# A change to a kernel

A Trainium2 kernel in Tile for eight cores. Each change is traced through the code before it is run; then its result is given, and at the end why.

## The inputs

From the reference program:

~~~python
D_MODEL = 1024
BATCH = 1
SEQ = 512
DEPTH = 2
GRID_W = 64
CTX_LEN = 256
N_MIXERS = 2
EXPAND = 2
E_HY = EXPAND * D_MODEL
FILTER_EMB = 33
FILTER_WIDTH = 64
DECAY_TARGET = 1e-2
FAST_DECAY_PCT = 0.3
SLOW_DECAY_PCT = 1.5
MAX_DECAY = math.log(DECAY_TARGET) / FAST_DECAY_PCT
MIN_DECAY = math.log(DECAY_TARGET) / SLOW_DECAY_PCT
HEAD_DIM = 128
N_HEADS = (EXPAND * D_MODEL) // HEAD_DIM
N_KV = N_HEADS // 4
GROUP = N_HEADS // N_KV
QD = N_HEADS * HEAD_DIM
KVD = N_KV * HEAD_DIM
ROPE_AXIS_DIM = HEAD_DIM // 2
ROPE_THETA = 10000.0
Q_BLOCK = 128
EPS = 1e-6
kernel_name = "hybrid_hyena_gqa_prefix_dit"
_drawn_inputs = setup_float32
def setup_float32(seed: int = 0) -> dict:
    key = jax.random.key(0)
    ks = jax.random.split(key, 32)
    f32 = jnp.float32
    na = (DEPTH + 1) // 2
    nb = DEPTH // 2
    def nrm(k, shape, scale):
        return jax.random.normal(k, shape, f32) * scale
    return {
        "x": nrm(ks[0], (BATCH, SEQ, D_MODEL), 1.0),
        "c": nrm(ks[1], (BATCH, D_MODEL), 1.0),
        "ctx": nrm(ks[2], (BATCH, CTX_LEN, D_MODEL), 1.0),
        "c_ctx": nrm(ks[3], (D_MODEL,), 1.0),
        "norm_g": 1.0 + nrm(ks[4], (DEPTH, D_MODEL), 0.05),
        "ada_w": nrm(ks[5], (DEPTH, D_MODEL, 3 * D_MODEL), D_MODEL ** -0.5),
        "ada_b": nrm(ks[6], (DEPTH, 3 * D_MODEL), 0.02),
        "hy_w_in": nrm(ks[7], (na, D_MODEL, 4 * E_HY), D_MODEL ** -0.5),
        "hy_conv_w": nrm(ks[8], (na, 3, 3 * E_HY), 3 ** -0.5),
        "hy_conv_b": nrm(ks[9], (na, 3 * E_HY), 0.02),
        "hy_fw1": nrm(ks[10], (na, FILTER_EMB, FILTER_WIDTH), FILTER_EMB ** -0.5),
        "hy_fb1": nrm(ks[11], (na, FILTER_WIDTH), 0.02),
        "hy_fw2": nrm(ks[12], (na, FILTER_WIDTH, FILTER_WIDTH), FILTER_WIDTH ** -0.5),
        "hy_fb2": nrm(ks[13], (na, FILTER_WIDTH), 0.02),
        "hy_fw3": nrm(ks[14], (na, FILTER_WIDTH, FILTER_WIDTH), FILTER_WIDTH ** -0.5),
        "hy_fb3": nrm(ks[15], (na, FILTER_WIDTH), 0.02),
        "hy_fw4": nrm(ks[16], (na, FILTER_WIDTH, 2 * E_HY), FILTER_WIDTH ** -0.5),
        "hy_freq": 1.0 + nrm(ks[17], (na, FILTER_WIDTH), 0.05),
        "hy_d": nrm(ks[18], (na, E_HY), 0.5),
        "hy_w_out": nrm(ks[19], (na, E_HY, D_MODEL), E_HY ** -0.5),
        "at_w_in": nrm(ks[20], (nb, D_MODEL, 2 * QD + 2 * KVD), D_MODEL ** -0.5),
        "at_q_g": 1.0 + nrm(ks[21], (nb, HEAD_DIM), 0.05),
        "at_k_g": 1.0 + nrm(ks[22], (nb, HEAD_DIM), 0.05),
        "at_w_out": nrm(ks[23], (nb, QD, D_MODEL), QD ** -0.5),
    }
def setup_float32(seed=0):
    import zlib
    import numpy as np
    out = dict(_drawn_inputs(seed))
    spreads = {}
    factors = {'ctx': 3.006,
     'hy_conv_b': 4.311,
     'hy_fb1': 8.0,
     'hy_fb2': 8.0,
     'hy_fb3': 8.0,
     'hy_freq': 8.0,
     'at_q_g': 8.0,
     'at_k_g': 8.0}
    for name, (base, spread) in spreads.items():
        noise = np.random.default_rng([zlib.crc32(name.encode()), seed]).standard_normal(out[name].shape)
        drawn = base * np.exp(spread * noise) if base else spread * noise
        out[name] = __import__('jax').numpy.asarray(drawn.astype(out[name].dtype))
    for name, factor in factors.items():
        out[name] = (out[name] * factor).astype(out[name].dtype)
    return out
def setup_inputs():
    return {k: jnp.asarray(v).astype(jnp.bfloat16) for k, v in setup_float32(0).items()}
~~~

## The kernel

This version passes the check below. Parts that the changes do not touch are left out, as marked.

~~~python
import math
import numpy as np
import ml_dtypes
import concourse.bass as bass
from concourse import mybir
F32 = mybir.dt.float32
BF16 = mybir.dt.bfloat16
FP16 = mybir.dt.float16
ALU = mybir.AluOpType
AF = mybir.ActivationFunctionType
AX = mybir.AxisListType
GROUPS = [list(range(8))]
EPS = 1e-6
LENS = {"l": 512, "c": 256}
OWN = {"l": 64, "c": 32}
MAGIC = 12582912.0
TWO_PI = 6.283185
def input_shard_spec():
    a8 = ("core_a", "core_b", "hbm")
    return {
        "x": (None, a8, None),
        "ctx": (None, a8, None),
        "c": (None, a8),
        "c_ctx": (a8,),
        "ada_w": (None, a8, None),
    }
def _time_order(L):
    return np.concatenate([np.arange(0, L, 2), np.arange(1, L, 2)])
def _freq_order(L):
    lo = np.arange(L // 2)
    return np.concatenate([lo, L - 1 - lo])
def _consts():
# ... lines 33 to 37 left out
    for L in (512, 256):
# ... lines 39 to 45 left out
        mm = np.arange(L // 2) + 0.5
# ... lines 47 to 50 left out
        tl = np.linspace(0.0, 1.0, L, dtype=np.float32).astype(f8)
        dec.append(np.exp(-tl[t][:, None] * deltas[None]).reshape(L // 128, 128, 2048).transpose(1, 0, 2))
        ang = 2.0 * np.pi * np.arange(L) / L
        fr = np.linspace(1e-4, 15, 16, dtype=np.float32).astype(f8)
        z = np.concatenate([tl[:, None], np.cos(np.outer(ang, fr)), -np.sin(np.outer(ang, fr))], 1)
        zt.append(z[t].T)
    f16 = np.float16
    for i, L in ((0, 512), (2, 256)):
# ... lines 59 to 68 left out
    col = np.tile(np.arange(64), 8)
# ... lines 70 to 76 left out
def kernel(tc, ins, outs):
    nc = tc.nc
    K = _consts()
# ... lines 80 to 82 left out
    SYNC = mybir.DependencyInfo(mybir.DependencyClass.Sync, mybir.DependencyReason.DATA)
    from contextlib import ExitStack
    with ExitStack() as st:
# ... lines 86 to 92 left out
        def S(shape, dt, name):
            return sb.tile(shape, dt, name=name)
        def T(shape, dt, name):
            return cur_pool[0].tile(shape, dt, name=name)
        cnt = [0]
        def uniq(p):
            cnt[0] += 1
            return "%s%d" % (p, cnt[0])
        def W(shape, dt, tag, bufs=2):
            return cur_pool[0].tile(shape, dt, name=uniq(tag), tag=tag, bufs=bufs)
        def V16(tag, bufs=1):
            return W([128, 1024], FP16, tag, bufs)
        def V3(tag, a, b, bufs=1):
            return V16(tag, bufs)[:, 0:a * b].rearrange("p (a b) -> p a b", a=a)
        def PMM():
            return pp[0].tile([128, 512], F32, name=uniq("mm"), tag="mm", bufs=nmm[0])
        def PBIG():
            return pp[0].tile([128, 2, 512], F32, name=uniq("big"), tag="big", bufs=2)
        def PTP(dt=FP16):
            return pp[0].tile([128, 1024], dt, name=uniq("tp"), tag="tp", bufs=2)
        ET = mybir.EngineType
        st.enter_context(tc.manual_schedule(engines={ET.PE, ET.DVE, ET.Activation, ET.Pool, ET.SP}))
        def gather(every, mine, pattern, kw):
            with tc.collective(replica_groups=GROUPS, shared_outs=[every], sems=1) as cc:
                (recv,) = cc.sems
                inc = cc.remote_dma_broadcast_einops(every, mine, remote_sem=recv, **{kw: pattern})
                cc.wait_inc(recv, inc, acquire=[every])
        bq = []
        depth = [3]
        def bulk(out, in_, after=None):
            i = nc.sync.dma_start(out=out, in_=in_)
            d = depth[0]
            if len(bq) >= d:
                tc.add_manual_dep(i.ins, bq[-d].ins.name, SYNC, reason="pace loads")
            if after is not None:
                tc.add_manual_dep(i.ins, after.ins.name, SYNC, reason="pace loads")
            bq.append(i)
            return i
        warm = S([128, 4], F32, "warm")
        nc.vector.memset(warm[:], 0.0)
        xt = S([96, 1024], BF16, "xt")
        crow = T([2, 128], BF16, "crow")
# ... lines 135 to 144 left out
        NG, NB = 0, 16
        win = {}
        def load_win(seg, after=None):
            t = T([128, 8, 256], BF16, "win%d" % seg)
            bulk(t[:], ins["hy_w_in"][0, :, bass.ds(pid * 256 + seg * 2048, 256)].rearrange("(k p) n -> p k n", p=128), after)
            win[seg] = t
        nc.sync.dma_start(out=xt[0:64, :], in_=ins["x"][0, :, :])
        nc.scalar.dma_start(out=xt[64:96, :], in_=ins["ctx"][0, :, :])
# ... lines 153 to 155 left out
        nc.sync.dma_start(out=z2, in_=dram["z2"][:, :])
        nc.scalar.activation(out=warm[:, 0:2], in_=warm[:, 2:4], func=AF.Silu)
        nc.scalar.dma_start(out=crow[0:1, :], in_=ins["c"][:, :])
        nc.scalar.dma_start(out=crow[1:2, :], in_=ins["c_ctx"][:].unsqueeze(0))
# ... lines 160 to 168 left out
        NW, NV, ND = 0, 18, 24
# ... lines 170 to 189 left out
        def keep_warm(n):
            ps = PMM()
            for _ in range(n):
                nc.tensor.matmul(ps[:, 0:256], lhsT=zeros[:, 0:128], rhs=zeros[:], start=True, stop=True)
        def rsqrt(out, ss, n, p, w, name):
            v = S([128, w], F32, "v" + name)
            nc.vector.tensor_scalar(out=v[0:p, :], in0=ss, scalar1=1.0 / n, scalar2=EPS, op0=ALU.mult, op1=ALU.add)
            nc.gpsimd.tensor_tensor(out=out, in0=v[0:p, :], in1=mhalf[0:p, 0:w], op=ALU.pow)
        junk = S([128, 128], BF16, "junk")
        junk0 = W([128, 1536], FP16, "am", 1)[:, 0:1024]
        ss0 = S([96, 1], F32, "ss0")
        nc.scalar.activation(out=junk0[0:96, :], in_=xt[:], func=AF.Square, accum_out=ss0[:])
        nc.scalar.dma_start(out=fw1[:], in_=ins["hy_fw1"][0:1, :, :].to_broadcast([2, 33, 64]))
        nc.scalar.dma_start(out=rowsA[0:16, :], in_=ins["norm_g"][:, :].rearrange("i (k p) -> (i k) p", p=128))
# ... lines 204 to 206 left out
        dg0 = T([96, 96], FP16, "dg0")
        nc.vector.tensor_scalar(out=dg0[:], in0=id16[0:96, 0:96], scalar1=r0[:], scalar2=None, op0=ALU.mult)
        sc = S([128, 2], FP16, "sc")
        tp = PTP(BF16)
        nc.tensor.transpose(tp[:, 0:2], crow[:], idb[0:2, 0:2])
        nc.scalar.activation(out=sc[:], in_=tp[:, 0:2], func=AF.Silu)
        own = {}
        HO = {"l": (0, 64), "c": (64, 96)}
        pso = [PMM() for _ in range(3)]
        for k in range(8):
            nc.tensor.matmul(pso[k // 4][:, 64 * (k % 4):64 * (k % 4) + 64], lhsT=xt[0:64, 128 * k:128 * k + 128], rhs=dg0[0:64, 0:64], start=True, stop=True)
# ... lines 218 to 227 left out
        def hsl(s, k):
            if s == "l":
                return xl[k // 4][:, :, (k % 4) * 64:(k % 4) * 64 + 64]
            return xc[:, :, k * 32:k * 32 + 32]
# ... lines 232 to 234 left out
        def ada_mm(i):
            ps = PMM()
            for m in range(24):
                nc.tensor.matmul(ps[:, 2 * m:2 * m + 2], lhsT=adaw[i][:, 128 * m:128 * m + 128], rhs=sc[:], start=True, stop=True)
            return nc.scalar.copy(part[i][:], ps[:, 0:48])
        gb = [S([128, 8], F32, "adagb%d" % i) for i in range(2)]
        def ada_pre(i):
            nc.vector.scalar_tensor_tensor(out=gb[i][:], in0=colsA[:, NB + 24 * i + 8:NB + 24 * i + 16], scalar=1.0, in1=colsA[:, NG + 8 * i:NG + 8 * i + 8], op0=ALU.add, op1=ALU.mult)
        def ada_fin(i):
            ev = evs[i][:].rearrange("p r f -> p f r")
            md = S([128, 24, 2], F32, "adam%d" % i)
            mf = md[:].rearrange("p m v -> p (m v)")
            g = S([128, 8, 2], F32, "adag%d" % i)
            nc.vector.tensor_reduce(out=mf[:, 0:32], in_=ev[:, 0:32, :], axis=AX.X, op=ALU.add)
            nc.vector.tensor_tensor(out=g[:], in0=md[:, 8:16, :], in1=colsA[:, NG + 8 * i:NG + 8 * i + 8].unsqueeze(2).to_broadcast([128, 8, 2]), op=ALU.mult)
            nc.vector.tensor_tensor(out=md[:, 0:8, :], in0=md[:, 0:8, :], in1=colsA[:, NB + 24 * i:NB + 24 * i + 8].unsqueeze(2).to_broadcast([128, 8, 2]), op=ALU.add)
            nc.vector.tensor_tensor(out=g[:], in0=g[:], in1=gb[i][:].unsqueeze(2).to_broadcast([128, 8, 2]), op=ALU.add)
            return g, md
        def ada_gate(i, md):
            ev = evs[i][:].rearrange("p r f -> p f r")
            mf = md[:].rearrange("p m v -> p (m v)")
            nc.vector.tensor_reduce(out=mf[:, 32:48], in_=ev[:, 32:48, :], axis=AX.X, op=ALU.add)
            nc.vector.tensor_tensor(out=md[:, 16:24, :], in0=md[:, 16:24, :], in1=colsA[:, NB + 24 * i + 16:NB + 24 * i + 24].unsqueeze(2).to_broadcast([128, 8, 2]), op=ALU.add)
        part0 = ada_mm(0)
        with tc.collective(replica_groups=GROUPS, shared_outs=[evs[0][:], xl[0][:], xl[1][:], xc[:]], sems=4) as cc:
            ag = [(evs[0][:], part[0][:]), (xl[0][:], own["l"][0]), (xl[1][:], own["l"][1]), (xc[:], own["c"])]
            incs = [cc.remote_dma_broadcast_einops(o, i, remote_sem=s, repeat="R p f -> S p R f") for (o, i), s in zip(ag, cc.sems)]
            for (o, i), s, inc in zip(ag, cc.sems, incs):
                cc.wait_inc(s, inc, acquire=[o])
        def xt_turn():
            tp = PTP(BF16)
            for k in range(8):
                nc.tensor.transpose(tp[:, 96 * k:96 * k + 96], xt[:, 128 * k:128 * k + 128], idb[0:96, 0:96])
            return tp
# ... lines 269 to 272 left out
        for hf in range(2):
            nc.vector.tensor_scalar(out=bd1[:, 64 * hf:64 * hf + 64], in0=fw1[:], scalar1=z2[:, 384 + hf:385 + hf], scalar2=None, op0=ALU.mult)
        frq = T([128, 4], F32, "frq")
        nc.vector.tensor_scalar(out=frq[:, 0:1], in0=colsF[:, 0:1], scalar1=1.0 / (2.0 * math.pi), scalar2=None, op0=ALU.mult)
        nc.vector.tensor_tensor(out=frq[:, 1:4], in0=frq[:, 0:1].to_broadcast([128, 3]), in1=colsF[:, 1:4], op=ALU.mult)
        def fill_a():
            nc.vector.tensor_copy(out=colsA[:], in_=tpA[:, 0:64])
        fills = {0: (fill_a, lambda: ada_pre(0))}
        def sin_layer(ps, i, out):
            fa, fb = fills.get(i, (lambda: None, lambda: None))
            r = W([128, 384], F32, "sr", 1)
            m = W([128, 384], F32, "sm", 1)
            nc.vector.tensor_scalar(out=r[:], in0=ps, scalar1=frq[:, 0:1], scalar2=frq[:, i + 1:i + 2], op0=ALU.mult, op1=ALU.add)
            fa()
            nc.vector.tensor_scalar(out=m[:], in0=r[:], scalar1=MAGIC, scalar2=MAGIC, op0=ALU.add, op1=ALU.subtract)
            fb()
            nc.vector.tensor_tensor(out=r[:], in0=r[:], in1=m[:], op=ALU.subtract)
            nc.scalar.activation(out=m[:] if out is None else out, in_=r[:], func=AF.Sin, scale=TWO_PI)
            return m
        def mlp_mm(i, cur):
            ps = PMM()
            nc.tensor.matmul(ps[:, 0:384], lhsT=bd1[:] if i == 0 else bd23[:, i - 1, :], rhs=z2[:, 0:384] if i == 0 else cur[:], start=True, stop=True)
            return ps
        def mlp_act(i, ps):
            if i < 2:
                return sin_layer(ps[:, 0:384], i, None)
            sin_layer(ps[:, 0:384], i, h3[:])
            nc.vector.tensor_copy(out=hz[0:64, 0:1], in_=h3[0:64, 0:1])
            nc.vector.tensor_copy(out=hz[64:128, 0:1], in_=h3[64:128, 128:129])
        ps_l0 = mlp_mm(0, None)
        for hf in range(2):
            nc.vector.tensor_copy(out=bd23[64 * hf:64 * hf + 64, :, 64 * hf:64 * hf + 64], in_=fw23[64 * hf:64 * hf + 64, :, :])
# ... lines 305 to 321 left out
        VEC = {"l": 0, "c": 1}
# ... lines 323 to 335 left out
        for q in range(2):
            bulk(adaw[1][:, 1536 * q:1536 * q + 1536], ins["ada_w"][1, :, 1536 * q:1536 * q + 1536])
        wout = [S([128, 16, 1024], BF16, "wout0"), None]
        def load_wout(i, name, after=None):
            v = ins[name][0, :, :].rearrange("(r h p) d -> p h r d", p=128, h=2)
            w = wout[i][:].rearrange("p (r h) d -> p h r d", h=2)
            for h in range(2):
                for q in range(4):
                    bulk(w[:, h, 2 * q:2 * q + 2, :], v[:, h, 2 * q:2 * q + 2, :], after)
# ... lines 345 to 348 left out
        def load_qkv(after):
            depth[0] = 2
            bulk(wqkv[:, :, 0:256], aw[:, :, bass.ds(pid * 256, 256)], after)
            bulk(wqkv[:, :, 256:384], aw[:, :, bass.ds(kvp * 128 + 2048, 128)])
            bulk(wqkv[:, :, 384:512], aw[:, :, bass.ds(kvp * 128 + 2560, 128)])
            bulk(wz[:], aw[:, :, bass.ds(pid * 256 + 3072, 256)])
        def modulate(s):
            v_ = VEC[s]
            for k in range(8):
                sc1, sc2 = gsc0[:, k, v_:v_ + 1], md0[:, k, v_:v_ + 1]
                if s == "c":
                    nc.gpsimd.tensor_scalar(out=hsl(s, k), in0=hsl(s, k), scalar1=sc1, scalar2=sc2, op0=ALU.mult, op1=ALU.add)
                elif k not in (2, 6):
                    nc.vector.tensor_scalar(out=hsl(s, k), in0=hsl(s, k), scalar1=sc1, scalar2=sc2, op0=ALU.mult, op1=ALU.add)
                else:
                    nc.scalar.activation(out=hsl(s, k), in_=hsl(s, k), func=AF.Identity, scale=sc1, bias=sc2)
        SD = W([128, 3072], FP16, "sd", 1)[:].rearrange("p (t a b) -> p t a b", t=6, a=2)
        AM = W([128, 1536], FP16, "am", 1)[:].rearrange("p (t b) -> p t b", t=6)
        def filter_taps(tiles):
            out = []
            for t in tiles:
# ... lines 370 to 373 left out
                ps = pp[0].tile([128, 512], F32, name=uniq("tf"), tag="tp", bufs=2)
# ... lines 375 to 378 left out
            return out
        def filter_decay(tp_):
            for t, ps in tp_:
                nc.vector.tensor_tensor(out=SD[:, t, :, :], in0=ps[:].rearrange("p (a b) -> p a b", a=2),
                                        in1=dect[:, t, :].unsqueeze(1).to_broadcast([128, 2, 256]), op=ALU.mult)
        def filter_abs(tiles):
            for t in tiles:
                ab = W([128, 2, 256], FP16, "ab")
                nc.scalar.activation(out=ab[:], in_=SD[:, t, :, :], func=AF.Abs)
                nc.vector.tensor_tensor(out=AM[:, t, :], in0=ab[:, 0, :], in1=ab[:, 1, :], op=ALU.max)
        FOFF = {"l": 0, "c": 2048}
        NOFF = {"l": 2560, "c": 3584}
        SPEC = {}
        UD = {}
        def spectrum(s, fls=None):
            L = LENS[s]
            nk, nl = L // 128, L // 256
            t0 = 0 if s == "l" else 4
            if s not in SPEC:
                SPEC[s] = [T([128, nl, 2, 256], BF16, "Kr" + s), T([128, nl, 2, 256], BF16, "Ki" + s)]
            hk = nk // 2
            for fl in (range(nl) if fls is None else fls):
                for cs in range(2):
                    ps = PMM()
                    base = FOFF[s] + cs * nk * (L // 2)
                    nbase = NOFF[s] + cs * hk * (L // 2)
                    for hi in range(2):
                        for kt in range(nk):
                            if hi == 1 and (kt >= hk) == (cs == 0):
                                c0 = nbase + (kt % hk) * (L // 2) + fl * 128
                            else:
                                c0 = base + kt * (L // 2) + fl * 128
                            nc.tensor.matmul(ps[:, 256 * hi:256 * hi + 256], lhsT=filt[:, c0:c0 + 128], rhs=SD[:, t0 + kt, cs, :],
                                             start=(kt == 0), stop=(kt == nk - 1))
                    nc.scalar.copy(SPEC[s][cs][:, fl, :, :].rearrange("p a b -> p (a b)"), ps[:])
        def l1norm(s):
            L = LENS[s]
            nk = L // 128
            t0 = 0 if s == "l" else 4
            ps = PMM()
            for h in range(2):
                for kk in range(nk):
                    nc.tensor.matmul(ps[:, h:h + 1], lhsT=AM[:, t0 + kk, 128 * h:128 * h + 128], rhs=ones16[:, 0:1],
                                     start=(kk == 0), stop=(kk == nk - 1))
            il = T([128, 4], F32, "il" + s)
            nc.vector.tensor_scalar(out=il[:, 2:4], in0=ps[:, 0:2], scalar1=float(L) / 64.0, scalar2=None, op0=ALU.mult)
            nc.vector.reciprocal(il[:, 0:2], il[:, 2:4])
            dl = T([128, 2], F32, "dl" + s)
            nc.vector.scalar_tensor_tensor(out=dl[:], in0=il[:, 2:4], scalar=0.5, in1=colsB[:, ND:ND + 2], op0=ALU.mult, op1=ALU.mult)
            dd = T([128, 2, 128], FP16, "dd" + s)
            for h in range(2):
                nc.vector.tensor_scalar(out=dd[:, h, :], in0=id16, scalar1=dl[:, h:h + 1], scalar2=None, op0=ALU.mult)
            UD[s] = dd
            SPEC[s].append(il)
        def proj(s, seg, h):
            L = LENS[s]
            ps = PMM()
            for k in range(8):
                nc.tensor.matmul(ps[:, 0:L], lhsT=win[seg][:, k, 128 * h:128 * h + 128], rhs=hsl(s, k), start=(k == 0), stop=(k == 7))
            return ps
        def half(tag, L, bufs):
            return W([128, 512], FP16, tag, bufs)[:, 0:L]
        def conv_c(s, seg, ps2):
            L = LENS[s]
            o = [half("cv", L, 4) for _ in range(2)]
            for h in range(2):
                b = colsB[:, NV + 2 * seg + h:NV + 2 * seg + h + 1]
                nc.scalar.activation(out=o[h], in_=ps2[h][:, 0:L], func=AF.Identity, bias=b, scale=colsB[:, NW + 6 + 2 * seg + h:NW + 6 + 2 * seg + h + 1])
            return o
        def conv_s(s, seg, ps2, o):
            L = LENS[s]
            wc = [[colsB[:, NW + 6 * j + 2 * seg + h:NW + 6 * j + 2 * seg + h + 1] for j in range(3)] for h in range(2)]
            for h in range(2):
                nc.vector.scalar_tensor_tensor(out=o[h][:, 1:L], in0=ps2[h][:, 0:L - 1], scalar=wc[h][0], in1=o[h][:, 1:L], op0=ALU.mult, op1=ALU.add)
            for h in range(2):
                nc.vector.scalar_tensor_tensor(out=o[h][:, 0:L - 1], in0=ps2[h][:, 1:L], scalar=wc[h][2], in1=o[h][:, 0:L - 1], op0=ALU.mult, op1=ALU.add)
            return o
        def conv(s, seg, ps2):
            return conv_s(s, seg, ps2, conv_c(s, seg, ps2))
        HY = {}
        def make_u(s, x1, vv):
            L = LENS[s]
            H = L // 2
            u = [half("u", L, 2) for h in range(2)]
            eo = [half("eo", L, 2).rearrange("p (e t) -> p e t", e=2) for h in range(2)]
            for h in range(2):
                nc.vector.tensor_tensor(out=u[h], in0=x1[h], in1=vv[h], op=ALU.mult)
            for h in range(2):
                rev = u[h][:, 0:H][:, ::-1]
                nc.vector.tensor_tensor(out=eo[h][:, 0, :], in0=u[h][:, H:L], in1=rev, op=ALU.add)
                nc.vector.tensor_tensor(out=eo[h][:, 1, :], in0=u[h][:, H:L], in1=rev, op=ALU.subtract)
            HY[s] = [eo, eo]
        def turn_u(s):
            L = LENS[s]
            nm = L // 256
            eo = HY[s][1]
            eoT_ = V16("eoT")
            eoT = eoT_[:, 0:nm * 512].rearrange("p (e m c) -> p e m c", e=2, m=nm)
            tp = PTP()
            for h in range(2):
                for e in range(2):
                    for m in range(nm):
                        j = ((e * nm + m) * 2 + h) * 128
                        nc.tensor.transpose(tp[:, j:j + 128], eo[h][:, e, 128 * m:128 * m + 128], id16)
            nc.scalar.copy(eoT_[:, 0:nm * 512], tp[:, 0:nm * 512])
            HY[s][1] = eoT
        def gate_z(s, zb):
            L = LENS[s]
            sz = [half("sz", L, 2) for h in range(2)]
            for h in range(2):
                nc.scalar.activation(out=sz[h], in_=zb[h][:, 0:L], func=AF.Silu)
            return sz
        def gate_c(s, seg, ps2):
            L = LENS[s]
            o = [half("cx", L, 2) for _ in range(2)]
            for h in range(2):
                wc = [colsB[:, NW + 6 * j + 2 * seg + h:NW + 6 * j + 2 * seg + h + 1] for j in range(3)]
                b = colsB[:, NV + 2 * seg + h:NV + 2 * seg + h + 1]
                nc.scalar.activation(out=o[h], in_=ps2[h][:, 0:L], func=AF.Identity, bias=b, scale=wc[1])
                if h == 1 and s == "l":
                    continue
                ta = half("ta", L, 2)
                tb = half("ta", L, 2)
                nc.scalar.activation(out=ta[:, 1:L], in_=ps2[h][:, 0:L - 1], func=AF.Copy, scale=wc[0])
                nc.scalar.activation(out=tb[:, 0:L - 1], in_=ps2[h][:, 1:L], func=AF.Copy, scale=wc[2])
                nc.gpsimd.tensor_tensor(out=o[h][:, 1:L], in0=o[h][:, 1:L], in1=ta[:, 1:L], op=ALU.add)
                nc.gpsimd.tensor_tensor(out=o[h][:, 0:L - 1], in0=o[h][:, 0:L - 1], in1=tb[:, 0:L - 1], op=ALU.add)
            return o
        def gate_s(s, seg, ps2, o):
            L = LENS[s]
            wc = [colsB[:, NW + 6 * j + 2 * seg + 1:NW + 6 * j + 2 * seg + 2] for j in range(3)]
            nc.vector.scalar_tensor_tensor(out=o[1][:, 1:L], in0=ps2[1][:, 0:L - 1], scalar=wc[0], in1=o[1][:, 1:L], op0=ALU.mult, op1=ALU.add)
            nc.vector.scalar_tensor_tensor(out=o[1][:, 0:L - 1], in0=ps2[1][:, 1:L], scalar=wc[2], in1=o[1][:, 0:L - 1], op0=ALU.mult, op1=ALU.add)
        def gate(s, x0, sz):
            L = LENS[s]
            x0g = [half("x0g", L, 2) for h in range(2)]
            for h in range(2):
                nc.vector.tensor_tensor(out=x0g[h], in0=x0[h], in1=sz[h], op=ALU.mult)
            HY[s].append(x0g)
        def fft_fwd(s):
            L = LENS[s]
            nf, nm = L // 128, L // 256
            eoT = HY[s][1]
            Kr, Ki = SPEC[s][:2]
            fo = FOFF[s]
            Y = T([128, nf, 2, 256], BF16, "Y" + s)
            def fin_y(f, m1, m2):
                nc.vector.tensor_tensor(out=Y[:, f, 0, :], in0=m1[:, 0, :], in1=m2[:, 0, :], op=ALU.subtract)
                nc.vector.tensor_tensor(out=Y[:, f, 1, :], in0=m1[:, 1, :], in1=m2[:, 1, :], op=ALU.add)
            for f in range(nf):
                ps = PMM()
                for e in range(2):
                    for m in range(nm):
                        c0 = fo + e * nm * L + m * L + f * 128
                        nc.tensor.matmul(ps[:, 256 * e:256 * e + 256], lhsT=fwd[:, c0:c0 + 128], rhs=eoT[:, e, m, :], start=(m == 0), stop=(m == nm - 1))
                U = W([128, 2, 256], BF16, "U")
                nc.scalar.copy(U[:].rearrange("p a b -> p (a b)"), ps[:])
                m1 = W([128, 2, 256], BF16, "m1")
                m2 = W([128, 2, 256], BF16, "m2")
                nc.vector.tensor_tensor(out=m1[:], in0=U[:], in1=Kr[:, f % (nf // 2), f // (nf // 2), :].unsqueeze(1).to_broadcast([128, 2, 256]), op=ALU.mult)
                nc.vector.tensor_tensor(out=m2[:], in0=U[:, ::-1, :], in1=Ki[:, f % (nf // 2), f // (nf // 2), :].unsqueeze(1).to_broadcast([128, 2, 256]), op=ALU.mult)
                if f:
                    fin_y(f - 1, *mm_)
                mm_ = (m1, m2)
            fin_y(nf - 1, *mm_)
            HY[s].append(Y)
        def fft_out(s):
            L = LENS[s]
            HY[s].append([S([128, L], FP16, "g_%d%s" % (h, s)) for h in range(2)])
        def fft_inv(s, h):
            L = LENS[s]
            H = L // 2
            nf = L // 128
            eo, _, Y, x0g, g = HY[s]
            il = SPEC[s][2]
            fo = FOFF[s]
            ps = PMM()
            for e in range(2):
                for f in range(nf):
                    c0 = fo + e * nf * H + f * H
                    nc.tensor.matmul(ps[:, e * H:e * H + H], lhsT=Y[:, f, e, 128 * h:128 * h + 128], rhs=inv[:, c0:c0 + H], start=(e == 0 and f == 0), stop=False)
            nc.tensor.matmul(ps[:, 0:L], lhsT=UD[s][:, h, :], rhs=eo[h].rearrange("p e t -> p (e t)"), start=False, stop=True)
            ys = W([128, 512], FP16, "ys")
            nc.scalar.activation(out=ys[:, 0:L], in_=ps[:, 0:L], func=AF.Identity, scale=il[:, h:h + 1])
            yy = W([128, 512], FP16, "yy")
            nc.vector.tensor_tensor(out=yy[:, H:L], in0=ys[:, 0:H], in1=ys[:, H:L], op=ALU.add)
            nc.vector.tensor_tensor(out=yy[:, 0:H][:, ::-1], in0=ys[:, 0:H], in1=ys[:, H:L], op=ALU.subtract)
            HY[s + "_last"] = nc.vector.tensor_tensor(out=g[h][:], in0=yy[:, 0:L], in1=x0g[h], op=ALU.mult)
            return g
        def a2a_half(g, s, name):
            ev = S([128, 8, OWN[s]], FP16, name)
            gather(ev[:], g, "R p (S t) -> S p R t", "rearrange")
            return ev
        def out_half(ps, gA, w, s, h, ks=(0, 8)):
            n = OWN[s]
            for k in range(*ks):
                for r in range(8):
                    nc.tensor.matmul(ps[k // 4][:, (k % 4) * n:(k % 4) * n + n], lhsT=w[:, 2 * r + h, 128 * k:128 * k + 128], rhs=gA[:, r, :],
                                     start=(h == 0 and k % 4 == 0 and r == 0), stop=(h == 1 and k % 4 == 3 and r == 7))
        def res_tile(n):
            return sb.tile([128, 8, 64], FP16, name=uniq("res"), tag="res", bufs=2)[:, :, 0:n]
        def residual(ps, md, s, base, out):
            n = OWN[s]
            v_ = VEC[s]
            y = res_tile(n)
            for q in range(2):
                nc.vector.tensor_tensor(out=y[:, 4 * q:4 * q + 4, :], in0=ps[q][:, 0:4 * n].rearrange("p (k t) -> p k t", k=4), in1=md[:, 16 + 4 * q:20 + 4 * q, v_:v_ + 1].to_broadcast([128, 4, n]), op=ALU.mult)
            for q in range(2):
                nc.vector.tensor_tensor(out=out[:, 4 * q:4 * q + 4, :], in0=y[:, 4 * q:4 * q + 4, :], in1=base[:, 4 * q:4 * q + 4, :], op=ALU.add)
        X1 = {}
        def layer1_x(s, ps):
            n = OWN[s]
            o, e = HO[s]
            x1 = S([128, 8, n], FP16, "x1" + s)
            residual(ps, md0, s, xT[:, :, o:e], x1[:])
            sq = S([128, 8, n], BF16, "sq" + s)
            for q in range(2):
                nc.scalar.activation(out=sq[:, 4 * q:4 * q + 4, :], in_=x1[:, 4 * q:4 * q + 4, :], func=AF.Square)
            X1[s] = [x1, sq]
        def layer1_rms(s):
            n = OWN[s]
            v_ = VEC[s]
            x1, sq = X1[s]
            p2 = PMM()
            for k in range(8):
                nc.tensor.matmul(p2[0:n, 0:1], lhsT=sq[:, k, :], rhs=ones16[:, 0:1], start=(k == 0), stop=(k == 7))
            r = S([64, 1], F32, "r1" + s)
            rsqrt(r[0:n, :], p2[0:n, 0:1], 1024, n, 1, "n1" + s)
            return r, p2
        def layer1_xg(s):
            n = OWN[s]
            v_ = VEC[s]
            x1, sq = X1[s]
            xg = res_tile(n)
            nc.vector.tensor_tensor(out=xg, in0=x1[:], in1=gsc1[:, :, v_:v_ + 1].to_broadcast([128, 8, n]), op=ALU.mult)
            return xg
        def layer1_norm(s, r, p2, xg):
            n = OWN[s]
            v_ = VEC[s]
            dg = S([64, 64], FP16, "dg" + s)
            nc.vector.tensor_scalar(out=dg[0:n, 0:n], in0=id16[0:n, 0:n], scalar1=r[0:n, :], scalar2=None, op0=ALU.mult)
            p3 = p2[:, 64:128]
            nc.tensor.matmul(p3[:, 0:n], lhsT=ones16[0:n, :], rhs=dg[0:n, 0:n], start=True, stop=True)
            ho = [S([128, 4, n], FP16, "ho%d%s" % (q, s)) for q in range(2)]
            for q in range(2):
                nc.vector.tensor_tensor(out=ho[q][:], in0=xg[:, 4 * q:4 * q + 4, :], in1=p3[:, 0:n].unsqueeze(1).to_broadcast([128, 4, n]), op=ALU.mult)
            for q in range(2):
                X1[s + "_last"] = nc.vector.tensor_tensor(out=ho[q][:], in0=ho[q][:], in1=sh1[:, 4 * q:4 * q + 4, v_:v_ + 1].to_broadcast([128, 4, n]), op=ALU.add)
            ev = [S([128, 4, 8 * n], FP16, "h1%d%s" % (q, s)) for q in range(2)]
            with tc.collective(replica_groups=GROUPS, shared_outs=[ev[0][:], ev[1][:]], sems=2) as cc:
                inc = [cc.remote_dma_broadcast_einops(ev[q][:], ho[q][:], remote_sem=cc.sems[q], repeat="R p k t -> S p k (R t)") for q in range(2)]
                for q in range(2):
                    cc.wait_inc(cc.sems[q], inc[q], acquire=[ev[q][:]])
            return ev
        def proj2(s, seg):
            return [proj(s, seg, h) for h in range(2)]
        modulate("l")
        b1 = [PMM(), PMM()]
        for kh in range(2):
            for h in range(2):
                for k in range(4 * kh, 4 * kh + 4):
                    nc.tensor.matmul(b1[h][:], lhsT=win[1][:, k, 128 * h:128 * h + 128], rhs=hsl("l", k), start=(k == 0), stop=(k == 7))
        cur = mlp_act(1, ps_l1)
        nc.scalar.activation(out=w4c[:, 0, :], in_=w4[:, 1, :], func=AF.Copy, scale=-1.0)
        nc.scalar.copy(w4c[:, 1, :], w4[:, 1, :])
        modulate("c")
        tp = PTP(BF16)
        nc.tensor.transpose(tp[:, 0:26], rowsB[:], idb[0:26, 0:26])
        colsB = T([128, 26], F32, "colsB")
        nc.vector.tensor_copy(out=colsB[:], in_=tp[:, 0:26])
        ps_l2 = mlp_mm(2, cur)
        b2 = proj2("l", 2)
        x1_ = conv_c("l", 1, b1)
        mlp_act(2, ps_l2)
        conv_s("l", 1, b1, x1_)
        vv_ = conv_c("l", 2, b2)
        tf = filter_taps(range(2))
        filter_decay(tf)
        b0 = [proj("l", 0, 0)]
        conv_s("l", 2, b2, vv_)
        filter_abs(range(2))
        tf = filter_taps(range(2, 4))
        filter_decay(tf)
        b0.append(proj("l", 0, 1))
        x0_ = gate_c("l", 0, b0)
        make_u("l", x1_, vv_)
        spectrum("l", [0])
        turn_u("l")
        gate_s("l", 0, b0, x0_)
        filter_abs(range(2, 4))
        spectrum("l", [1])
        fft_fwd("l")
        b3 = proj2("l", 3)
        l1norm("l")
        sz = gate_z("l", b3)
        gate("l", x0_, sz)
        ada_gate(0, md0)
        ada_mm(1)
        gains = S([128, 2, 2, 128], FP16, "gains")
        sc_ = 128.0 ** -0.5
        nc.scalar.activation(out=gains[:, 0, 0, :], in_=gq[:, 0, :], func=AF.Copy, scale=sc_)
        nc.scalar.copy(gains[:, 0, 1, :], gq[:, 1, :])
        for hv in range(2):
            nc.scalar.copy(gains[:, 1, :, :].rearrange("p g (a b c) -> p g a b c", a=2, b=2)[:, :, :, hv, :],
                           gains[:, 0, :, :].rearrange("p g (a b c) -> p g a b c", a=2, b=2)[:, :, :, 1 - hv, :])
        gather(evs[1][:], part[1][:], "R p f -> S p R f", "repeat")
        fft_out("l")
        fft_inv("l", 0)
        gl = fft_inv("l", 1)
        load_qkv(HY["l_last"])
        gAl = [S([128, 8, 64], FP16, "gA%dl" % h) for h in range(2)]
        with tc.collective(replica_groups=GROUPS, shared_outs=[gAl[0][:], gAl[1][:]], sems=2) as cc:
            inc = [cc.remote_dma_broadcast_einops(gAl[h][:], gl[h][:], remote_sem=cc.sems[h], rearrange="R p (S t) -> S p R t") for h in range(2)]
            for h in range(2):
                cc.wait_inc(cc.sems[h], inc[h], acquire=[gAl[h][:]])
        tabs = S([128, 2, 4, 3, 128], FP16, "tabs")
        rope = rope_[:].rearrange("p (a t d) -> p a t d", a=2, t=4)
        for a in range(2):
            for hh in range(3):
                gi = 0 if hh < 2 else 1
                nc.gpsimd.tensor_tensor(out=tabs[:, a, :, hh, :], in0=rope[:, a, :, :],
                                        in1=gains[:, a, gi, :].unsqueeze(1).to_broadcast([128, 4, 128]), op=ALU.mult)
        bc1 = proj2("c", 1)
        cx1 = conv("c", 1, bc1)
        bc2 = proj2("c", 2)
        cvv = conv_c("c", 2, bc2)
        tf = filter_taps(range(4, 6))
        ada_pre(1)
        gsc1, md1 = ada_fin(1)
        ada_gate(1, md1)
        sh1 = S([128, 8, 2], FP16, "sh1")
        nc.vector.tensor_copy(out=sh1[:], in_=md1[:, 0:8, :])
        conv_s("c", 2, bc2, cvv)
        make_u("c", cx1, cvv)
        ps = [PMM(), PMM()]
        out_half(ps, gAl[0], wout[0], "l", 0)
        out_half(ps, gAl[1], wout[0], "l", 1)
        layer1_x("l", ps)
        bc0 = [proj("c", 0, 0)]
        rl = layer1_rms("l")
        xgl = layer1_xg("l")
        bc0.append(proj("c", 0, 1))
        h1l = layer1_norm("l", *rl, xgl)
        filter_decay(tf)
        filter_abs(range(4, 6))
        turn_u("c")
        spectrum("c")
        fft_fwd("c")
        bc3 = proj2("c", 3)
        cx0 = gate_c("c", 0, bc0)
        csz = gate_z("c", bc3)
        l1norm("c")
        gate("c", cx0, csz)
        fft_out("c")
        for h in range(2):
            gc = fft_inv("c", h)
        gAc = [S([128, 8, 32], FP16, "gA%dc" % h) for h in range(2)]
        with tc.collective(replica_groups=GROUPS, shared_outs=[gAc[0][:], gAc[1][:]], sems=2) as cc:
            inc = [cc.remote_dma_broadcast_einops(gAc[h][:], gc[h][:], remote_sem=cc.sems[h], rearrange="R p (S t) -> S p R t") for h in range(2)]
            for h in range(2):
                cc.wait_inc(cc.sems[h], inc[h], acquire=[gAc[h][:]])
        est.close()
        pst.close()
        pp[0] = st.enter_context(tc.psum_pool(name="psB", bufs=1, reuse_waits="tile"))
        nmm[0] = 2
        cur_pool[0] = st.enter_context(tc.sbuf_pool(name="late", bufs=1, reuse_waits="tile"))
        wout[1] = T([128, 16, 1024], BF16, "wout1")
        qT = T([128, 2, 512], FP16, "qT")
        kT = T([128, 768], FP16, "kT")
        V = T([128, 6, 128], FP16, "V")
        rq = T([128, 6, 4], F32, "rq")
        ssq = T([128, 6, 4], F32, "ssq")
        vsq = T([128, 6, 4], F32, "vsq")
        def head_rsqrt(t, a, b):
            nc.vector.tensor_scalar(out=vsq[:, t, a:b], in0=ssq[:, t, a:b], scalar1=1.0 / 128, scalar2=EPS, op0=ALU.mult, op1=ALU.add)
            nc.gpsimd.tensor_tensor(out=rq[:, t, a:b], in0=vsq[:, t, a:b], in1=mhalf[:, a:b], op=ALU.pow)
        def qkv_mm(tt, ps=None, ks=(0, 8)):
            if ps is None:
                ps = PMM() if tt % 2 == 0 else PBIG()[:, 0, :]
            for k in range(*ks):
                nc.tensor.matmul(ps[:], lhsT=h1l[k // 4][:, k % 4, 128 * tt:128 * tt + 128], rhs=wqkv[:, k, :], start=(k == 0), stop=(k == 7))
            return ps
        def qkv_ev(tt, ps):
            for hh in range(3):
                nc.scalar.activation(out=junk[:, 0:128], in_=ps[:, 128 * hh:128 * hh + 128], func=AF.Square, accum_out=ssq[:, tt, hh:hh + 1])
            p16 = W([128, 3, 128], FP16, "p16")
            nc.scalar.copy(p16[:].rearrange("p a b -> p (a b)"), ps[:, 0:384])
            nc.scalar.copy(V[:, tt, :], ps[:, 384:512])
            return p16
        def qkv_rope(tt, p16):
            head_rsqrt(tt, 0, 3)
            t1 = W([128, 3, 128], FP16, "t1")
            t2 = W([128, 3, 128], FP16, "t2")
            nc.vector.tensor_tensor(out=t1[:], in0=p16[:], in1=tabs[:, 0, tt, :, :], op=ALU.mult)
            v5 = lambda ap: ap.rearrange("p h (a b c) -> p (h a) b c", a=2, b=2)
            for half in range(2):
                nc.vector.tensor_tensor(out=v5(t2[:])[:, :, half, :], in0=v5(p16[:])[:, :, 1 - half, :], in1=v5(tabs[:, 1, tt, :, :])[:, :, half, :], op=ALU.mult)
            nc.vector.tensor_tensor(out=t1[:], in0=t1[:], in1=t2[:], op=ALU.add)
            kk = W([128, 128], FP16, "kk")
            nc.vector.tensor_scalar(out=kk[:], in0=t1[:, 2, :], scalar1=rq[:, tt, 2:3], scalar2=None, op0=ALU.mult)
            return t1, kk
        def qkv_turn(tt, t1, kk):
            tp = PTP()
            for hh in range(2):
                nc.tensor.transpose(tp[:, 128 * hh:128 * hh + 128], t1[:, hh, :], id16)
            nc.tensor.transpose(tp[:, 256:384], kk[:], id16)
            nc.scalar.copy(qT[:, :, 128 * tt:128 * tt + 128], tp[:, 0:256].rearrange("p (a b) -> p a b", a=2))
            nc.vector.tensor_copy(out=kT[:, 128 * tt:128 * tt + 128], in_=tp[:, 256:384])
        gz = T([128, 2, 512], FP16, "gz")
        def z_gate(h):
            ps = PMM()
            for k in range(8):
                nc.tensor.matmul(ps[:], lhsT=wz[:, k, 128 * h:128 * h + 128], rhs=h1l[k // 4][:, k % 4, :], start=(k == 0), stop=(k == 7))
            th = W([128, 512], FP16, "th")
            nc.scalar.activation(out=th[:], in_=ps[:], func=AF.Tanh, scale=0.5)
            nc.vector.scalar_tensor_tensor(out=gz[:, h, :], in0=th[:], scalar=1.0, in1=ps[:], op0=ALU.add, op1=ALU.mult)
        def ctx_mm(cc):
            ps = PMM()
            for k in range(8):
                nc.tensor.matmul(ps[:, 0:256], lhsT=h1c[k // 4][:, k % 4, 128 * cc:128 * cc + 128], rhs=wqkv[:, k, 256:512], start=(k == 0), stop=(k == 7))
            nc.scalar.activation(out=junk[:, 0:128], in_=ps[:, 0:128], func=AF.Square, accum_out=ssq[:, 4 + cc, 2:3])
            return ps
        def ctx_turn(ps2):
            v2 = lambda t: t[:, 4:6, 2]
            nc.vector.tensor_scalar(out=v2(vsq), in0=v2(ssq), scalar1=1.0 / 128, scalar2=EPS, op0=ALU.mult, op1=ALU.add)
            nc.gpsimd.tensor_tensor(out=v2(rq), in0=v2(vsq), in1=mhalf[:, 0:2], op=ALU.pow)
            for cc in range(2):
                nc.scalar.copy(V[:, 4 + cc, :], ps2[cc][:, 128:256])
            kc = [W([128, 128], FP16, "kc") for _ in range(2)]
            tp = PTP()
            for cc in range(2):
                nc.vector.scalar_tensor_tensor(out=kc[cc][:], in0=ps2[cc][:, 0:128], scalar=rq[:, 4 + cc, 2:3], in1=gains[:, 0, 1, :], op0=ALU.mult, op1=ALU.mult)
                nc.tensor.transpose(tp[:, 128 * cc:128 * cc + 128], kc[cc][:], id16)
            nc.scalar.copy(kT[:, 512:768], tp[:, 0:256])
        p0 = qkv_ev(0, qkv_mm(0))
        p1 = qkv_ev(1, qkv_mm(1))
        qk0 = qkv_rope(0, p0)
        ps = [PBIG()[:, 0, :], PMM()]
        out_half(ps, gAc[0], wout[0], "c", 0)
        out_half(ps, gAc[1], wout[0], "c", 1)
        layer1_x("c", ps)
        qkv_turn(0, *qk0)
        ps2 = qkv_mm(2, None, (0, 6))
        rc = layer1_rms("c")
        xgc = layer1_xg("c")
        qkv_mm(2, ps2, (6, 8))
        ps3 = qkv_mm(3, None, (0, 3))
        h1c = layer1_norm("c", *rc, xgc)
        load_wout(1, "at_w_out", X1["c_last"])
        qkv_mm(3, ps3, (3, 8))
        p2_ = qkv_ev(2, ps2)
        p3_ = qkv_ev(3, ps3)
        qk1 = qkv_rope(1, p1)
        z_gate(0)
        qkv_turn(1, *qk1)
        qk2 = qkv_rope(2, p2_)
        z_gate(1)
        nc.scalar.activation(out=warm[:, 0:2], in_=warm[:, 2:4], func=AF.Exp)
        pc = [ctx_mm(cc) for cc in range(2)]
        qkv_turn(2, *qk2)
        qk3 = qkv_rope(3, p3_)
        ctx_turn(pc)
        qkv_turn(3, *qk3)
        og = [T([128, 512], FP16, "og%d" % h) for h in range(2)]
        fin = T([128, 8, 64], BF16, "fin")
        tiles = [(h, tt) for h in range(2) for tt in range(4)]
        AT = {}
        def at_scores(i):
            h, tt = tiles[i]
            big = PBIG()
            s_ = big[:].rearrange("p a b -> p (a b)")[:, 0:768]
            q_ = qT[:, h, 128 * tt:128 * tt + 128]
            nc.tensor.matmul(s_[:, 0:512], lhsT=q_, rhs=kT[:, 0:512], start=True, stop=True)
            nc.tensor.matmul(s_[:, 512:768], lhsT=q_, rhs=kT[:, 512:768], start=True, stop=True)
            nm_ = W([128, 2], F32, "nm")
            nc.vector.tensor_reduce(out=nm_[:, 0:1], in_=s_, axis=AX.X, op=ALU.max, negate=True)
            AT[i] = (s_, nm_)
        def at_recip(i):
            P, sm = AT[i]
            rs = W([128, 1], F32, "rs_")
            nc.vector.reciprocal(rs[:], sm[:])
            AT[i] = (P, rs)
        def at_exp(i):
            h, tt = tiles[i]
            s_, nm_ = AT[i]
            nc.vector.tensor_tensor(out=nm_[:, 1:2], in0=nm_[:, 0:1], in1=rq[:, tt, h:h + 1], op=ALU.mult)
            P = W([128, 768], FP16, "P", 3)
            sm = W([128, 1], F32, "sm_", 3)
            nc.scalar.activation(out=P[:], in_=s_, func=AF.Exp, bias=nm_[:, 1:2], scale=rq[:, tt, h:h + 1], accum_out=sm[:])
            AT[i] = (P, sm)
        def at_norm(i):
            P, rs = AT[i]
            nc.vector.tensor_scalar(out=P[:], in0=P[:], scalar1=rs[:], scalar2=0.5, op0=ALU.mult, op1=ALU.mult)
        def at_turn(i):
            P, _ = AT[i]
            tp = PTP()
            for j in range(6):
                nc.tensor.transpose(tp[:, 128 * j:128 * j + 128], P[:, 128 * j:128 * j + 128], id16)
            PT = W([128, 768], FP16, "PT")
            nc.scalar.copy(PT[:], tp[:, 0:768])
            AT[i] = PT
        def at_values(i):
            h, tt = tiles[i]
            PT = AT[i]
            po = PMM() if i < 5 else PBIG()[:, 0, :]
            for j in range(6):
                nc.tensor.matmul(po[:, 0:128], lhsT=V[:, j, :], rhs=PT[:, 128 * j:128 * j + 128], start=(j == 0), stop=(j == 5))
            nc.vector.tensor_tensor(out=og[h][:, 128 * tt:128 * tt + 128], in0=po[:, 0:128], in1=gz[:, h, 128 * tt:128 * tt + 128], op=ALU.mult)
        oA = []
        yps = None
        for i in range(11):
            if i < 8:
                at_scores(i)
            if 1 <= i <= 8:
                at_recip(i - 1)
            if 2 <= i <= 9:
                at_turn(i - 2)
            if i < 8:
                at_exp(i)
            if 1 <= i <= 8:
                at_norm(i - 1)
            if i >= 3:
                at_values(i - 3)
            if i == 6:
                oA.append(a2a_half(og[0][:], "l", "oA0"))
            if i >= 8:
                if i == 8:
                    yps = [PMM(), PMM()]
                out_half(yps, oA[0], wout[1], "l", 0, ((0, 3), (3, 6), (6, 8))[i - 8])
        oA.append(a2a_half(og[1][:], "l", "oA1"))
        out_half(yps, oA[1], wout[1], "l", 1)
        residual(yps, md1, "l", X1["l"][0][:], fin[:])
        fo = [T([64, 512], BF16, "fo%d" % q) for q in range(2)]
        foA = [T([64, 8, 512], BF16, "foA%d" % q) for q in range(2)]
        ov = outs[0][0, :, :].rearrange("(r t) (h d) -> h t r d", r=8, h=2)
        for q in range(2):
# ... lines 915 to 917 left out
            nc.scalar.copy(fo[q][:], tp[0:64, 0:512])
        with tc.collective(replica_groups=GROUPS, shared_outs=[foA[0][:], foA[1][:]], sems=2) as cc:
            inc = [cc.remote_dma_broadcast_einops(foA[q][:], fo[q][:], remote_sem=cc.sems[q], repeat="R p f -> S p R f") for q in range(2)]
            for q in range(2):
                cc.wait_inc(cc.sems[q], inc[q], acquire=[foA[q][:]])
        for q in range(2):
            nc.sync.dma_start(out=ov[q], in_=foA[q][:])
~~~

## The check

Each version is built for the chip and then run in the instruction-level simulator with its race detector on. The run must end, and the outputs must be finite and agree with the reference within bounds. A version can fail by a data race, a semaphore race, a deadlock, NaN or inf, wrong values, a read of memory that it has not written, or a refusal by the build. The simulator fills memory that was never written with NaN and refuses most reads of bytes that still belong to an earlier tile. Tile gives a tile its slot at its first write; tiles of one tag take their slots in the order in which the code first writes them, while other ready work may be reordered; a deadlock over slots is found when the kernel is built.

## Change 1, to the kernel above

~~~diff
--- before.py
+++ after.py
@@ -488,10 +488,11 @@
             for h in range(2):
                 nc.scalar.activation(out=sz[h], in_=zb[h][:, 0:L], func=AF.Silu)
             return sz
-        def gate_c(s, seg, ps2):
-            L = LENS[s]
-            o = [half("cx", L, 2) for _ in range(2)]
-            for h in range(2):
+        def gate_c(s, seg, ps2, o=None, hs=(0, 1)):
+            L = LENS[s]
+            if o is None:
+                o = [half("cx", L, 2) for _ in range(2)]
+            for h in hs:
                 wc = [colsB[:, NW + 6 * j + 2 * seg + h:NW + 6 * j + 2 * seg + h + 1] for j in range(3)]
                 b = colsB[:, NV + 2 * seg + h:NV + 2 * seg + h + 1]
                 nc.scalar.activation(out=o[h], in_=ps2[h][:, 0:L], func=AF.Identity, bias=b, scale=wc[1])
@@ -715,19 +716,20 @@
         out_half(ps, gAl[1], wout[0], "l", 1)
         layer1_x("l", ps)
         bc0 = [proj("c", 0, 0)]
+        filter_decay(tf)
         rl = layer1_rms("l")
         xgl = layer1_xg("l")
+        cx0 = gate_c("c", 0, bc0, None, (0,))
+        filter_abs(range(4, 6))
         bc0.append(proj("c", 0, 1))
         h1l = layer1_norm("l", *rl, xgl)
-        filter_decay(tf)
-        filter_abs(range(4, 6))
+        gate_c("c", 0, bc0, cx0, (1,))
         turn_u("c")
         spectrum("c")
+        l1norm("c")
         fft_fwd("c")
         bc3 = proj2("c", 3)
-        cx0 = gate_c("c", 0, bc0)
         csz = gate_z("c", bc3)
-        l1norm("c")
         gate("c", cx0, csz)
         fft_out("c")
         for h in range(2):
@@ -810,35 +812,34 @@
                 nc.vector.scalar_tensor_tensor(out=kc[cc][:], in0=ps2[cc][:, 0:128], scalar=rq[:, 4 + cc, 2:3], in1=gains[:, 0, 1, :], op0=ALU.mult, op1=ALU.mult)
                 nc.tensor.transpose(tp[:, 128 * cc:128 * cc + 128], kc[cc][:], id16)
             nc.scalar.copy(kT[:, 512:768], tp[:, 0:256])
+        nc.scalar.activation(out=warm[:, 0:2], in_=warm[:, 2:4], func=AF.Exp)
         p0 = qkv_ev(0, qkv_mm(0))
         p1 = qkv_ev(1, qkv_mm(1))
         qk0 = qkv_rope(0, p0)
+        qk1 = qkv_rope(1, p1)
         ps = [PBIG()[:, 0, :], PMM()]
         out_half(ps, gAc[0], wout[0], "c", 0)
         out_half(ps, gAc[1], wout[0], "c", 1)
         layer1_x("c", ps)
         qkv_turn(0, *qk0)
-        ps2 = qkv_mm(2, None, (0, 6))
+        ps2 = qkv_mm(2, None, (0, 4))
         rc = layer1_rms("c")
         xgc = layer1_xg("c")
-        qkv_mm(2, ps2, (6, 8))
-        ps3 = qkv_mm(3, None, (0, 3))
+        qkv_mm(2, ps2, (4, 8))
         h1c = layer1_norm("c", *rc, xgc)
         load_wout(1, "at_w_out", X1["c_last"])
-        qkv_mm(3, ps3, (3, 8))
+        ps3 = qkv_mm(3)
         p2_ = qkv_ev(2, ps2)
         p3_ = qkv_ev(3, ps3)
-        qk1 = qkv_rope(1, p1)
-        z_gate(0)
         qkv_turn(1, *qk1)
         qk2 = qkv_rope(2, p2_)
+        z_gate(0)
+        qk3 = qkv_rope(3, p3_)
+        qkv_turn(2, *qk2)
+        pc = [ctx_mm(cc) for cc in range(2)]
         z_gate(1)
-        nc.scalar.activation(out=warm[:, 0:2], in_=warm[:, 2:4], func=AF.Exp)
-        pc = [ctx_mm(cc) for cc in range(2)]
-        qkv_turn(2, *qk2)
-        qk3 = qkv_rope(3, p3_)
+        qkv_turn(3, *qk3)
         ctx_turn(pc)
-        qkv_turn(3, *qk3)
         og = [T([128, 512], FP16, "og%d" % h) for h in range(2)]
         fin = T([128, 8, 64], BF16, "fin")
         tiles = [(h, tt) for h in range(2) for tt in range(4)]
~~~

### Trace

1. The hunks, in order.
 - `gate_c` gains `o=None, hs=(0, 1)`; tags "cx" and "ta" (2 slots each) and the projection PSUM tile.
 - Context part of layer 0: `filter_decay(tf)` moves before `layer1_rms("l")`. `gate_c` splits into h=0 after `layer1_xg`, and h=1 after `layer1_norm`. `filter_abs(range(4, 6))` lands between the gate's first half and `proj("c", 0, 1)`. `l1norm("c")` moves before `fft_fwd`. These touch tags "tp", "mm", "ab", "cx", "ta" and the buffers `SD`, `AM`.
 - Late part: the Exp warm activation moves ahead of `qkv_ev(0)`. `qkv_rope(1)` moves up (tags "p16", "t1", "t2", "kk"). Tile 2's matmuls split 0-4 and 4-8, and tile 3's become one block after `layer1_norm("c")`. `z_gate(0)`, `qkv_rope(3)`, `qkv_turn(2)`, `pc`, `z_gate(1)`, `qkv_turn(3)`, `ctx_turn(pc)` take a new order. These touch tags "mm" (2), "big" (2), "tp" (2) and "th" (2).

2. `gate_c` split. The call with `None, (0,)` makes both "cx" handles and writes `o[0]`; the later call passes `cx0` and writes `o[1]`. Both calls use `bc0`, a list: at the first call only `bc0[0]` exists and only `ps2[0]` is indexed, and `bc0.append` precedes the second. The "cx" slots were held by `x0_`, last read in `gate("l", x0_, sz)`, much earlier. For s = "c" the `continue` is not taken, so each half writes `ta` and `tb` in full over the ranges that Pool reads, `1:L` and `0:L - 1`. The two "ta" slots of h=0 are freed by Pool adds that precede those of h=1. The later `gate("c", cx0, csz)` sees both halves written.

3. Does the earlier `filter_decay(tf)` read something unwritten? `tf` comes from `filter_taps(range(4, 6))`, printed well before (its body is partly left out). It writes `SD[:, 4:6]`, and `filter_abs` after it reads `SD` and writes `AM[:, 4]` and `AM[:, 5]`. `spectrum("c")` reads `SD`, `l1norm("c")` reads `AM`; both still follow. The two "tp" tiles are released sooner than before, ahead of `turn_u`'s `PTP()`.

4. `l1norm("c")` before `fft_fwd("c")`. `SPEC["c"]` already has two entries from `spectrum`; the append makes `il` index 2, and `fft_fwd` takes `SPEC[s][:2]`. `fft_inv` reads `SPEC[s][2]` and `UD[s]` later. The "mm" tile of `l1norm` is consumed by the DVE scalar multiplication inside that same function, so it does not stay live. The early count `nmm[0]` is on left-out lines, but the PSUM holders here are only shortened: `bc0[0]` is now read before `proj("c", 0, 1)`, and `bc0[1]` before `turn_u`.

5. Late pool, tags other than "mm". "p16" has 2 slots: `p0`, `p1`, then `p2_` needs `qkv_rope(0)` finished and `p3_` needs `qkv_rope(1)`; both now come earlier in the code. "t1"/"kk": rope 0 and rope 1 fill both slots; rope 2 needs `qkv_turn(0)`, rope 3 needs `qkv_turn(1)`; both turns are written before them. "big": `qkv_mm(1)`, `ps[0]`, then `qkv_mm(3)` reuses the first, released by `qkv_ev(1)`. "tp": each turn reads its tile out before two more are taken. Nothing circular in these.

6. Tag "mm" after `nmm[0] = 2`, so slots a and b, taken in code order:
 - `qkv_mm(0)`: a, read by `qkv_ev(0)`.
 - `ps[1]`: b, read by `residual` inside `layer1_x("c")`.
 - `qkv_mm(2)`: a; read by `qkv_ev(2)`.
 - `p2` of `layer1_rms("c")`: b; last read by the `ho` products in `layer1_norm`.
 - `z_gate(0)`: a or b, after `qkv_ev(2)` or `layer1_norm`; read by its Tanh and its `scalar_tensor_tensor`.
 - `ctx_mm(0)`: the other slot, once its readers are done.
 - `ctx_mm(1)`: the slot of `z_gate(0)`, after `z_gate(0)`.
 - `z_gate(1)`: the next tile, on the slot of `pc[0]`.

7. Is `pc[0]` free when `z_gate(1)` writes? Its readers are the Square in `ctx_mm`, then two inside `ctx_turn`: `nc.scalar.copy(V[:, 4 + cc, :], ps2[cc][:, 128:256])` on ACT and the `scalar_tensor_tensor` into `kc[cc]` on DVE with `in0=ps2[cc][:, 0:128]`. The new text has `pc = [...]`, `z_gate(1)`, `qkv_turn(3, *qk3)`, `ctx_turn(pc)`. So two of the three readers are written after `z_gate(1)`.

8. A later reader in the code need not be fatal: in the old order `p3_` was written before `qkv_rope(1, p1)` was issued, and there ACT simply waited for DVE, which waited on nothing of `p3_`. So the engines have to be followed here.
 - PE: `z_gate(1)`'s first matmul waits for the slot of `pc[0]`, hence for the ACT copy of `V[:, 4, :]` and the DVE write of `kc[0]`.
 - ACT: before that copy stands `z_gate(1)`'s `nc.scalar.activation(out=th[:], in_=ps[:], func=AF.Tanh, scale=0.5)`, which needs all eight of those matmuls.
 - DVE: before `kc[0]` stands `z_gate(1)`'s `scalar_tensor_tensor` on `in1=ps[:]`, which needs them too.
 The Trainium skill states that ACT and DVE queues are strict FIFO, and that PE matmuls start and complete in program order. The copy cannot overtake the Tanh. PE waits for ACT, ACT waits for PE.

9. Could a reordering by the builder break the ring by putting the `V` copies and `kc` writes ahead of the Tanh? The kernel enters `tc.manual_schedule(engines={ET.PE, ET.DVE, ET.Activation, ET.Pool, ET.SP})`, which names all five engines, so on its face the code's order is each engine's order. The old order had `z_gate(1)` before `pc`, and `ctx_turn(pc)` before any further "mm" tile (the first `at_values`), so at most two were live. With "mm" at 2 slots, the new order needs three live tiles.

10. Remaining moved lines. The Exp on `warm` only writes two columns that memset filled. Splitting tile 2 at 4 keeps start at k=0 and stop at 7, in its own bank while `p2` uses the other slot. `qkv_mm(3)` as one block uses a "big" tile, one accumulation group. `ctx_mm` reads `h1c`, assigned earlier. None of these adds a fault.

11. The forecast: steps 2 to 5 close, and step 8 leaves a certain cycle on every schedule that keeps the code's order, between the first matmul of `z_gate(1)` on the slot of `pc[0]` and `ctx_turn`'s reads of `pc[0]` behind `z_gate(1)`'s own Tanh. It is met while the kernel is built, ahead of any numerical result. The residue of doubt is whether the builder would move `ctx_turn`'s reads forward despite the manual schedule.

Verdict before the run: it deadlocks (chance of passing: 5 in 100).

### Result

The version deadlocked.

~~~text
concourse.bass_interp.DeadlockException: Deadlock detected!
Tile mm176_1484 (needed by I-1485, InstMatmult from kernel.py::793) is waiting for a slot of tag 'mm' of pool 'psB' (bufs=2); all of that tag's slots are held by mm174_1464, mm175_1474.
If the tiles on a line above must be live at the same time, raise bufs= for their tag or give some of them another tag.
Core 0, ins I-1486, InstMatmult from kernel.py::793 deadlocked waiting for instruction I-1485, InstMatmult from kernel.py::793 to start in instruction I-1486
Core 0, ins I-1487, InstMatmult from kernel.py::793 deadlocked waiting for instruction I-1486, InstMatmult from kernel.py::793 to start in instruction I-1487
Core 0, ins I-1494, InstActivation from kernel.py::795 deadlocked waiting for instruction I-1492, InstMatmult from kernel.py::793 to complete in instruction I-1494
Core 0, ins I-1495, InstTensorScalarPtr from kernel.py::796 deadlocked waiting for instruction I-1494, InstActivation from kernel.py::795 to complete in instruction I-1495
Core 0, ins I-1497, InstMatmult from kernel.py::785 deadlocked waiting for instruction I-1492, InstMatmult f
~~~

## Trying a fix

Steps 6 to 8 found this: mm176_1484 is the tile of `z_gate(1)`, and mm174_1464 and mm175_1474 are the two tiles of `pc`. I-1485 needs a slot, while I-1494, the Tanh, waits for I-1492. Writing `z_gate(1)` before `pc` keeps two live.

~~~diff
--- before.py
+++ after.py
@@ -837,6 +837,6 @@
         qk3 = qkv_rope(3, p3_)
         qkv_turn(2, *qk2)
+        z_gate(1)
         pc = [ctx_mm(cc) for cc in range(2)]
-        z_gate(1)
         qkv_turn(3, *qk3)
         ctx_turn(pc)
~~~

`z_gate(1)` takes a slot that `qkv_mm(2)` or `p2` left; `pc[0]` and `pc[1]` follow the two `z_gate` tiles, whose readers are all written earlier. The next "mm" tile belongs to `at_values(0)`, after `ctx_turn(pc)`. No tile or byte is added, and "th", "tp", "t1" and "kk" keep their order. The remaining risk is a fault that the deadlock hid, perhaps in the moved `gate_c` or `l1norm` lines; it looks small. Chance of passing: 93 in 100.

The patched version passed the check.

The pass confirms that writing `z_gate(1)` ahead of `pc` cures the deadlock, and that no fault was hidden behind it in this check; the patched version was not run on a chip. No wait or tile is added. Given up is one placement of change 1: the second gate's matmuls between those of `pc` and `qkv_turn(3)`. The other moves passed only together, so none is proven alone. No other printed place needs mending.

## Why change 1 failed

The rule is the code's own: 'mm' has two slots late in the kernel (`nmm[0] = 2`), and `manual_schedule` lists all five engines, so each keeps the order of the text. A tile cannot be freed if one of its readers stands behind work needing its slot and no other slot of the tag comes free.

Before the change `z_gate(1)` preceded `pc`, and `ctx_turn` preceded the next 'mm' tile, in `at_values`.

On a chip. The build stops while the instructions are being ordered, so no program exists and nothing reaches a chip.

The trace in hindsight. The forecast was right, by the real cause. Steps 6 to 8 decided it, and they hold.

The result settles step 9's doubt whether the builder might move the reads of `ctx_turn` forward: it did not. Steps 3 and 4 touch left-out lines (`filter_taps`, the early `nmm[0]`), but the finding does not rest on them. The message could not confirm steps 2 to 5 by itself; the patched version keeps those moves and passes, which supports them together.

To carry over. When calls are reordered under a manual schedule, list each tag's tiles in the new code order. Where a reader of a tile is written after the tile that needs its slot, follow the engines. It is harmless if that reader can run without the new tile, as with `p3_` and `qkv_rope(1, p1)` in the old order. It deadlocks if the reader stands, in its own queue or through waits on other engines, behind work that needs the new tile.
